# A change to a kernel

A Trainium2 kernel in raw Bass. Each change is traced through the code before it is run; then its result is given, and at the end why.

## The inputs

From the reference program:

~~~python
D_MODEL = 1024
BATCH = 1
SEQ = 256
DEPTH = 2
GRID_W = 64
CTX_LEN = 256
HEAD_DIM = 64
A_HEADS = 8
A_KV_HEADS = 2
A_GROUP = A_HEADS // A_KV_HEADS
B_HEADS = 4
C_GROUPS = 4
C_GROUP_DIM = 64
C_WIDTH = C_GROUPS * C_GROUP_DIM
POOL_WINDOWS = (2, 4, 8, 16)
NA_WIN_ROWS = 8
NA_WIN_COLS = 16
Q_BLOCK = 128
ROPE_THETA = 10000.0
AXIS_ROPE_DIM = HEAD_DIM // 2
N_BRANCHES = 3
D_FF = 2816
N_EXPERTS = 8
TOP_K = 2
D_FF_EXPERT = 3584
N_DENSE_LAYERS = (DEPTH + 1) // 2
N_MOE_LAYERS = DEPTH // 2
EPS = 1e-6
A_Q = A_HEADS * HEAD_DIM
A_KV = A_KV_HEADS * HEAD_DIM
B_W = B_HEADS * HEAD_DIM
IN_SPLITS = (A_Q, A_KV, A_KV, B_W, B_W, B_W, C_WIDTH, N_BRANCHES * D_MODEL)
IN_COLS = sum(IN_SPLITS)
kernel_name = "hybrid_parallel_gqa_natten_pool_moe_diffusion"
_drawn_inputs = setup_inputs
def setup_inputs(seed: int = 0) -> dict:
    key = jax.random.key(seed)
    ks = jax.random.split(key, 32)
    f32 = jnp.float32
    D = D_MODEL
    def nrm(k, shape, scale):
        return jax.random.normal(k, shape, f32) * scale
    return {
        "x": nrm(ks[0], (BATCH, SEQ, D), 1.0),
        "c": nrm(ks[1], (BATCH, D), 1.0),
        "ctx": nrm(ks[2], (BATCH, CTX_LEN, D), 1.0),
        "c_ctx": nrm(ks[3], (D,), 1.0),
        "w_mod": nrm(ks[4], (DEPTH, D, 6 * D), 0.5 * D ** -0.5),
        "b_mod": nrm(ks[5], (DEPTH, 6 * D), 0.02),
        "norm1_g": 1.0 + nrm(ks[6], (DEPTH, D), 0.02),
        "norm2_g": 1.0 + nrm(ks[7], (DEPTH, D), 0.02),
        "w_in": nrm(ks[8], (DEPTH, D, IN_COLS), D ** -0.5),
        "q_norm_g": 1.0 + nrm(ks[9], (DEPTH, HEAD_DIM), 0.02),
        "k_norm_g": 1.0 + nrm(ks[10], (DEPTH, HEAD_DIM), 0.02),
        "na_rel_bias": nrm(ks[11], (DEPTH, B_HEADS, 2 * NA_WIN_ROWS - 1, 2 * NA_WIN_COLS - 1), 0.5),
        "pool_w": nrm(ks[12], (DEPTH, C_GROUPS, C_GROUP_DIM, C_GROUP_DIM), C_GROUP_DIM ** -0.5),
        "pool_scale": 1.0 + nrm(ks[13], (DEPTH, C_WIDTH), 0.1),
        "w_branch_a": nrm(ks[14], (DEPTH, A_Q, D), A_Q ** -0.5),
        "w_branch_b": nrm(ks[15], (DEPTH, B_W, D), B_W ** -0.5),
        "w_branch_c": nrm(ks[16], (DEPTH, C_WIDTH, D), C_WIDTH ** -0.5),
        "w_out": nrm(ks[17], (DEPTH, D, D), D ** -0.5),
        "ffn_w1": nrm(ks[18], (N_DENSE_LAYERS, D, D_FF), D ** -0.5),
        "ffn_w3": nrm(ks[19], (N_DENSE_LAYERS, D, D_FF), D ** -0.5),
        "ffn_w2": nrm(ks[20], (N_DENSE_LAYERS, D_FF, D), D_FF ** -0.5),
        "router_w": nrm(ks[21], (N_MOE_LAYERS, D, N_EXPERTS), D ** -0.5),
        "router_b": nrm(ks[22], (N_MOE_LAYERS, N_EXPERTS), 0.01),
        "moe_w1": nrm(ks[23], (N_MOE_LAYERS, N_EXPERTS, D, D_FF_EXPERT), D ** -0.5),
        "moe_w3": nrm(ks[24], (N_MOE_LAYERS, N_EXPERTS, D, D_FF_EXPERT), D ** -0.5),
        "moe_w2": nrm(ks[25], (N_MOE_LAYERS, N_EXPERTS, D_FF_EXPERT, D), D_FF_EXPERT ** -0.5),
        "final_g": 1.0 + nrm(ks[26], (D,), 0.02),
    }
def setup_inputs(seed=0):
    import zlib
    import numpy as np
    out = dict(_drawn_inputs(seed))
    spreads = {}
    factors = {'norm1_g': 7.039,
     'norm2_g': 3.814,
     'q_norm_g': 8.0,
     'k_norm_g': 8.0,
     'na_rel_bias': 5.724,
     'router_b': 4.63,
     'final_g': 2.79}
    for name, (base, spread) in spreads.items():
        noise = np.random.default_rng([zlib.crc32(name.encode()), seed]).standard_normal(out[name].shape)
        drawn = base * np.exp(spread * noise) if base else spread * noise
        out[name] = __import__('jax').numpy.asarray(drawn.astype(out[name].dtype))
    for name, factor in factors.items():
        out[name] = (out[name] * factor).astype(out[name].dtype)
    return out
~~~

## The kernel

This version passes the check below. Parts that the changes do not touch are left out, as marked.

~~~python
from contextlib import ExitStack
import numpy as np
import concourse.bass as bass
from concourse import mybir
F32 = mybir.dt.float32
F32R = mybir.dt.float32r
I32 = mybir.dt.int32
ALU = mybir.AluOpType
ACT = mybir.ActivationFunctionType
AX = mybir.AxisListType.X
P = 128
D = 1024
DC = D // P
S = 256
T = 2 * S
CTX, LAT = 0, 1
DEPTH = 2
HD = 64
GRID_W = 64
# ... lines 20 to 26 left out
SLOTS = 96
PASSES = -(-S // SLOTS)
EPS = 1e-6
SLAB = 2048
RING = 3
MOE_RING = 14
BANKS = 5
# ... lines 34 to 44 stand in the diff
    for _l in range(DEPTH):
        VEC_COLS[_name, _l] = (_at, _at + _n)
        _at += _n
for _name, _n in (("final", DC), ("cond", 2 * DC), ("rw", DC * N_EXPERTS), ("rb", N_EXPERTS)):
    VEC_COLS[_name] = (_at, _at + _n)
    _at += _n
N_VEC = _at
W_IN_Q = (0, 1)
# ... lines 53 to 58 stand in the diff
def attention_steps(layer):
    return [(p, t) for p, (_, _, stream) in enumerate(attention_pairs(layer))
# ... lines 61 to 85 left out
def schedule():
    slabs, fills = [], []
    def mod(i):
        if i not in MOD_AT_START and i not in OUT_OF_RING:
            slabs.extend([("mod", 2 * i), ("mod", 2 * i + 1)])
        if i % 2 == 0:
            fills.append(("mod", i // 2))
    def turned_mod(g):
        fills.append(("turned_mod", g))
    def norm(key):
        fills.append(("stat", key))
    def last_blocks(key):
        for s in (CTX, LAT):
            for i, name in enumerate(LAST_BLOCKS[key]):
                fills.append(name + (s,))
                if (s, i) == (LAT, 0):
# ... lines 102 to 117 stand in the diff
            fills.append(("stat", (1, 1), LAT))
            fills.append(("in", 1, ("av", 0)))
            fills.extend(("in", 1, ("bk", m, LAT)) for m in range(2))
            fills.append(("in", 1, ("av", 1)))
        fills.extend(("in", layer, n) for n in names)
# ... lines 123 to 189 left out
SLABS, FILLS = schedule()
SPLITS = {k: n for n, k in enumerate(k for k in SLABS if is_split(k))}
OWN_PLACE = {("w1", 0, 0): 2, ("in", 1, W_IN_BK): 3, ("w3", 0, 0): 4, ("in", 1, W_IN_KV): 4}
IN_TURN = [k for k in SPLITS if k not in OWN_PLACE]
SPLIT_PLACE = {**{k: n % 2 for n, k in enumerate(IN_TURN)}, **OWN_PLACE}
def place_before(key):
    if key in OWN_PLACE or IN_TURN.index(key) < 2:
        return None
    return IN_TURN[IN_TURN.index(key) - 2]
SHARED = [("in", 0, 0), ("in", 0, 1), ("out", 0, 3), ("w2", 2, 3)]
SHARED += [("in", 1, s) for s in (1, W_IN_BQ, W_IN_BV, W_IN_U, *range(W_IN_GATE, 19))]
SHARED += [(kind, 1, j) for kind in ("proj", "out") for j in range(4)]
SHARED.sort(key=SPLITS.get)
def last_fill(slab):
    kind = slab[0]
    if kind == "in":
        _, layer, s = slab
# ... lines 207 to 215 left out
    elif kind in ("w1", "w3"):
# ... lines 217 to 232 left out
for _n in range(STEPS):
# ... lines 234 to 243 left out
def build(nc, a):
    with ExitStack() as ctx:
# ... lines 246 to 248 left out
        def sem(name):
            return ctx.enter_context(nc.semaphore(name))
        def psum(name, shape):
            return ctx.enter_context(nc.psum_tensor(name, shape, F32))
        ring = [at(f"slab{i}", 8 * i, [P, DC, 256]) for i in range(RING)]
# ... lines 254 to 260 stand in the diff
        Y_HI = at("Y_HI", 168, [P, DC, T], F32R)
        BK = at("BK", 72, [P, 2, T])
# ... lines 263 to 275 left out
        XT = at("XT", 116, [P, DC, T])
# ... lines 277 to 285 left out
        SQ_SUM, SQ = ({k: at(f"{n}{k[0]}{k[1]}", kb_ if k in ((0, 2), (1, 1)) else kb, [P, T])
# ... lines 287 to 296 left out
        CONST = at("CONST", 189, [P, N_CONST])
        VEC = at("VEC", 195, [P, N_VEC])
        kb = 195 + N_VEC * 4 / 1024
        small = {}
# ... lines 301 to 344 left out
        ident, ones, eps = const("ident"), const("ones"), const("eps")
        MOD = [small["mod0"], small["mod1"]]
        def mod_vec(layer, part, chunk, stream):
            col = (part * DC + chunk) * 2 + (1 - stream)
            return MOD[layer][:, col:col + 1]
        bank = [psum(f"bank{i}", [P, 512]) for i in range(BANKS)]
        turned_pair = psum("turned_pair", [P, 1024])
        turned = [turned_pair[:, 512 * i:512 * i + 512] for i in range(2)]
        pv_bank = psum("pv_bank", [P, 512])
# ... lines 354 to 359 stand in the diff
        side_in = [sem(f"side_in{i}") for i in range(2)]
        bcast_ready = {k: sem(f"bcast_ready{i}") for i, k in enumerate(((0, 1), (0, 2), (1, 1)))}
        hi_ready, lo_pool, lo_dve = sem("hi_ready"), sem("lo_pool"), sem("lo_dve")
# ... lines 363 to 375 left out
        sq_ready = {k: sem(f"sq_ready{i}") for i, k in enumerate(norms)}
        sq_summed = {k: sem(f"sq_summed{i}") for i, k in enumerate(norms)}
        stat_ready, final_rms, final_rrms = sem("stat_ready"), sem("final_rms"), sem("final_rrms")
        rrms_ready = {k: sem(f"rrms_ready{i}") for i, k in enumerate(norms)}
        tmp_ready = {k: sem(f"tmp_ready{i}") for i, k in enumerate(norms[0:3])}
# ... lines 381 to 383 left out
        h_lo_dve = {k: sem(f"h_lo_dve{i}") for i, k in enumerate(norms[0:3])}
        scale_ready = sem("scale_ready")
# ... lines 386 to 389 left out
        bias_in, bias_ready = [sem(f"bias_in{l}") for l in L], sem("bias_ready")
# ... lines 391 to 421 left out
        def wait_taken(eng, key):
            n = FILLS[key]
            eng.wait_ge(free[n % BANKS], n // BANKS + 1)
        def wait_mod(eng, i):
            if i % 2:
                wait_full(eng, ("mod", i // 2))
# ... lines 428 to 431 left out
        def wait_parts(eng, key):
            eng.wait_ge(lo_pool, SPLITS[key] + 1)
            if key in SHARED:
                eng.wait_ge(lo_dve, SHARED.index(key) + 1)
        def low_part(eng, engine, key, lo_col, hi_col, done):
            n, at = SPLITS[key], SLABS[key]
            eng.wait_ge(hi_ready, n + 1)
            eng.wait_ge(slab_in[at % RING], 16 * (at // RING + 1))
            raw, hi, lo = (t[:].rearrange("p k n -> p (k n)")[:, lo_col:hi_col]
# ... lines 441 to 448 stand in the diff
        LOW_BY_DVE = (0, 4)
        LOW_BY_POOL = (1, 2, 3, 5, 6, 7)
        def wait_first_h_low(eng, c):
            if c in LOW_BY_DVE:
                eng.wait_ge(h_lo_dve[0, 1], LOW_BY_DVE.index(c) + 1)
            else:
                eng.wait_ge(h_lo_ready, LOW_BY_POOL.index(c) + 1)
# ... lines 456 to 461 left out
        def root_col(layer, j, g, stream):
            tiles, first = (4, 2 * stream) if layer == 0 else (2, 0)
# ... lines 464 to 502 left out
        def _(sp):
            def slab_source(key):
# ... lines 505 to 513 left out
                _, part, i = key
# ... lines 515 to 517 left out
            def load_slab(n, key):
                if n >= RING:
                    before = order[n - RING]
                    if is_split(before):
                        wait_parts(sp, before)
                    else:
                        wait_mod(sp, before[1] // 2)
                dst = ring[n % RING].rearrange("p k n -> p (k n)")[:, 0:slab_size(key)]
# ... lines 526 to 533 stand in the diff
                    wait_full(sp, ("in", 0, ("u", 1)))
                else:
                    wait_mod(sp, OUT_OF_RING[n - 2])
                for m in range(2):
                    sp.dma_start(side_slab[2 * (n % 2) + m][:].rearrange("p k n -> p (k n)"), a["w_mod"][2 * i + m])\
# ... lines 539 to 541 left out
            def row_loads(n):
                if n == 4:
                    wait_full(sp, ("w3", 0, 0, 1, LAT))
                    sp.dma_start(COND_ROW[:].rearrange("p a n -> p (a n)"), a["cond_row"]).then_inc(cond_row_in, 16)
                for _ in range(ROW_LOADS.get(n, 0)):
                    r = next(row_at)
                    if r >= 3:
                        sp.wait_ge(rows_made, row_sums(r - 2))
                    sp.dma_start(row_slab[r % 3][:].rearrange("p a n -> p (a n)"), a["w_mod_rows"][r])\
                        .then_inc(row_in[r % 3], 16)
# ... lines 552 to 563 stand in the diff
                    sp.dma_start(BIAS[:].rearrange("p a h n -> p (a h n)"), a["rel_bias"][1]).then_inc(bias_in[1], 16)
                load_slab(n, order[n])
                if n >= ffn_at:
                    row_loads(n - ffn_at)
                if order[n][0] == "mod" and order[n][1] % 2 == 0:
# ... lines 569 to 585 left out
            def expert_rest(e, i):
                for k in range(MOE_RING, N_EXPERT_SLABS):
                    wait_slab_used(sp, k - MOE_RING, i)
# ... lines 589 to 594 left out
            wait_taken(sp, ("proj", 1, 3, 2, 1))
            for k in range(5):
                stream_load(k)
            for k in range(RING):
                wait_parts(sp, ("out", 1, 4 - RING + k))
                stream_load(5 + k)
            wait_full(sp, ("out", 1, 3, 1))
            for k in range(5 + RING, MOE_RING):
                stream_load(k)
            for k in range(MOE_RING, len(STREAM)):
                sp.wait_ge(slab_used, k - MOE_RING + 1)
# ... lines 606 to 609 left out
            def final(again):
                for c in (0, 6, 2, 4):
                    if c in LAST_CHUNKS:
                        sp.wait_ge(out_pool, 2 * again + 2)
                    else:
                        sp.wait_ge(out_ready, 6 * again + c + 2)
                    sp.dma_start(a["out"][:, S * c:S * (c + 2)], OUT[:, c:c + 2, :].rearrange("p k n -> p (k n)"))\
                        .then_inc(out_done, 16)
                if again:
                    sp.wait_ge(out_done, 16 * DC)
            most = most_tokens(sp)
            final(0)
            overflow_steps(sp, most, overflow, lambda: [sp.sem_inc(s, 16 * ROUNDS) for s in moe_in], final)
            sp.wait_ge(out_done, 16 * DC // 2)
        @block.gpsimd
        def _(pool):
# ... lines 626 to 634 stand in the diff
            def small_loads(layer):
                pool.dma_start(PW[:].rearrange("p a n -> p (a n)"), a["pool_w"][layer]).then_inc(pw_in, 16)
# ... lines 637 to 644 stand in the diff
                next_low_part()
            wait_full(pool, ("poolw", 0, 1))
            small_loads(1)
            for _ in range(W_IN_GATE + 2, W_IN_GATE + 20):
# ... lines 649 to 667 left out
            def final(again):
                pool.wait_ge(final_rrms, again + 1)
                for n, c in enumerate(LAST_CHUNKS):
                    pool.wait_ge(final_rms, 3 * again + n + 2)
                    nc.gpsimd.tensor_tensor(OUT[:, c, :], OUT[:, c, :], RINVF[:], ALU.mult).then_inc(out_pool, 1)
# ... lines 673 to 676 left out
        def _(pe):
            def fill(key):
                n = FILLS[key]
                if n >= BANKS:
                    pe.wait_ge(free[n % BANKS], n // BANKS)
                return bank[n % BANKS]
            def filled(ins, key):
                ins.then_inc(full[FILLS[key] % BANKS], 1)
            def slab(key):
                if is_split(key):
                    wait_parts(pe, key)
                    return w_hi[SPLIT_PLACE[key]], w_lo[SPLIT_PLACE[key]]
                n = SLABS[key]
                pe.wait_ge(slab_in[n % RING], 16 * (n // RING + 1))
                return (ring[n % RING],)
            mm = nc.tensor.matmul
# ... lines 693 to 710 left out
            def mod(i):
                key, second = ("mod", i // 2), i % 2
                out = acc(key) if second else fill(key)
                if i in MOD_AT_START:
                    w = start_slab[2 * i:2 * i + 2]
                    pe.wait_ge(start_in[i], 32)
                elif i in OUT_OF_RING:
                    n = OUT_OF_RING.index(i)
                    w = side_slab[2 * (n % 2):2 * (n % 2) + 2]
                    pe.wait_ge(side_in[n % 2], 32 * (n // 2 + 1))
                else:
                    w = [slab(("mod", 2 * i + n))[0] for n in range(2)]
                for k in range(DC):
                    at = 34 * k + 2 - 2 * second
                    for n in range(2):
                        q = 2 * n + k % 2
                        ins = mm(out[32 * q:32 * q + 32, 0:256], small["cond"][:, at:at + 32], w[n][:, k, :],
                                 start=k < 2 and not second, stop=k >= DC - 2 and second == 1)
                if second:
                    filled(ins, key)
                else:
# ... lines 732 to 739 stand in the diff
                    ins = mm(out[:, 8 * m:8 * m + 8], small["modrow"][:, row:row + P], const("fold"),
                             start=True, stop=True)
                filled(ins, ("turned_mod", g))
# ... lines 743 to 761 stand in the diff
                    ins = mm(out[:, P * t:P * t + P], small["rrms"][:, t:t + 1].to_broadcast([P, P]), ident,
                             start=True, stop=True)
                ins.then_inc(bcast_ready[key], 1)
            def stream_stat(key, s):
                out = fill(("stat", key, s))
                pe.wait_ge(sq_summed[key], DC - 1 + 4 * s)
# ... lines 768 to 790 left out
            def first_block(key, s, w, names):
                outs = [fill(name) for name in names]
# ... lines 793 to 841 left out
            def first_in_proj():
# ... lines 843 to 852 left out
                def by_token(name, w, tiles, c0, c1):
                    out = fill(("in", layer, name))
                    for n, t in enumerate(tiles):
                        ins = split_chain(out[:, n * (c1 - c0):(n + 1) * (c1 - c0)],
# ... lines 857 to 871 stand in the diff
                w = slab(("in", layer, W_IN_KV))
                for m in range(2):
                    by_token(("av", m), w, (2 * m, 2 * m + 1), 0, 256)
                w = slab(("in", layer, W_IN_BQ))
# ... lines 876 to 888 left out
                w = slab(("in", layer, W_IN_U))
                for m in range(2):
                    by_token(("u", m), w, (2 * m, 2 * m + 1), 0, 256)
# ... lines 892 to 897 stand in the diff
                             start=True, stop=True)
                filled(ins, ("qkstat", layer))
            def q_turn(layer):
                lo, hi = x_range(layer)
                out = fill(("qkturn", layer))
# ... lines 903 to 926 left out
            def attention(layer):
                pairs, steps = attention_pairs(layer), attention_steps(layer)
                c_lat = lat_col(layer)
                def scores(n):
# ... lines 931 to 934 left out
                    q, keys, _ = place(branch, j)
# ... lines 936 to 941 left out
                    outs = [fill(("score", layer, n, g)) for g in range(2)]
# ... lines 943 to 969 left out
                def values(p, n):
# ... lines 971 to 978 left out
                    tiles = 4 if stream == LAT else 2
# ... lines 980 to 1043 left out
            def out_proj(layer):
# ... lines 1045 to 1049 left out
                outs = [fill(("out", layer, 0, m)) for m in range(2)]
# ... lines 1051 to 1069 left out
            def feed_forward():
                done = 0
                for part, n in enumerate(PART_CHUNKS):
# ... lines 1073 to 1101 left out
                    outs = [fill(("down", part, 0, m)) for m in range(2)]
# ... lines 1103 to 1306 left out
                    scatter_quarter(n, gath[n % 2])
                pe.wait_ge(x_added, i * 4 + 4)
# ... lines 1309 to 1320 stand in the diff
                else:
                    first_in_proj()
# ... lines 1323 to 1351 left out
        def _(act):
            af = nc.scalar.activation
            hi_of = iter(SPLITS)
            def high_part():
                key = next(hi_of)
                act.wait_ge(slab_in[SLABS[key] % RING], 16 * (SLABS[key] // RING + 1))
                if place_before(key):
                    wait_full(act, last_fill(place_before(key)))
                elif key == ("w1", 0, 0):
                    for b in range(3):
                        for m in range(2):
                            wait_taken(act, ("proj", 0, 3, b, m))
                elif key == ("w3", 0, 0):
                    for b in range(3):
                        for m in range(2):
                            wait_full(act, ("proj", 0, 3, b, m))
                elif key in (("in", 1, W_IN_BK), ("in", 1, W_IN_KV)):
                    act.wait_ge(rows_made, row_sums(len(ROW_SLABS)))
                raw, hi = (t[:].rearrange("p k n -> p (k n)")[:, 0:slab_size(key)]
                           for t in (ring[SLABS[key] % RING], w_hi[SPLIT_PLACE[key]]))
                af(hi, raw, ACT.Copy).then_inc(hi_ready, 1)
            def squares(key, lo, hi, chunks, src_ready):
                if chunks[0] == 0 and key != (0, 1):
                    af(small["sqrt"][:], eps, ACT.Sqrt)
                for c in chunks:
# ... lines 1377 to 1383 stand in the diff
                    .then_inc(freed(("stat", key)), 1)
# ... lines 1385 to 1395 stand in the diff
                    af(H_FIRST[:, c % 4, S:T], TMP[:, c % 2, S:T], ACT.Identity, scale=scale[:, 2 * c:2 * c + 1],
                       bias=mod_vec(0, 0, c, LAT)).then_inc(h_ready, 1)
# ... lines 1398 to 1402 left out
            def norm_by_stream(key, after, names, between):
                layer, w = key
                part = 0 if w == 1 else 3
                def square(c, s):
                    i = LAST_BLOCKS[key].index(names[c])
                    wait_taken(act, LAST_BLOCKS[key][i] + (s,))
                    act.wait_ge(sq_summed[key], c - 2 + 4 * s)
                    af(sq_bank[c % 2][:, 0:S], XT[:, c, stream_cols(s)], ACT.Square).then_inc(sq_ready[key], 1)
# ... lines 1411 to 1470 left out
            def query_roots(layer):
# ... lines 1472 to 1474 left out
                af(small["qks"][:, 0:8 * tq].rearrange("p (j t c) -> p j t c", j=4, c=2), sums, ACT.Sqrt,
                   scale=1.0 / HD, bias=eps).then_inc(freed(("qkturn", layer)), 1)
# ... lines 1477 to 1524 left out
            def attention(layer):
                pairs, steps = attention_pairs(layer), attention_steps(layer)
                def exps(n):
# ... lines 1528 to 1532 left out
                    for g in range(2):
                        key = ("score", layer, n, g)
                        for qt in (t,) if stream == LAT else range(2):
# ... lines 1536 to 1538 left out
                            scale = small["qkr"][:, root:root + 1] if branch == "A" else 1.0
# ... lines 1540 to 1555 left out
                def result(p):
                    branch, j, stream = pairs[p]
                    chunk = j if branch == "A" else 4 + j
# ... lines 1559 to 1621 left out
            def feed_forward():
                before = None
                q = 0
                for part, n in enumerate(PART_CHUNKS):
                    for s in range(n // 2):
# ... lines 1627 to 1634 left out
                        before = ("w3", part, s)
# ... lines 1636 to 1650 left out
            def gathered_out(made, j, place, experts, src):
                act.wait_ge(gathered, made)
                rows = src[:, 0:2 * experts * SLOTS].rearrange("p (c e n) -> p c e n", c=2, e=experts)
                for c in range(2):
                    k = 2 * j + c
                    ins = af(HE[:, place:place + experts, k, :], rows[:, c], ACT.Identity,
                             scale=small["scale2"][:, 2 * k:2 * k + 1], bias=mod_vec(1, 3, k, LAT))
# ... lines 1658 to 1761 left out
            act.wait_ge(scale_ready, 4)
# ... lines 1763 to 1768 left out
            def final(again):
                for c in range(DC):
                    act.wait_ge(x_added, 4 * N_EXPERTS * PASSES if again else 4 * (N_EXPERTS - 1) + c // 2 + 1)
                    af(SQF[:, c, :], XT[:, c, S:T], ACT.Square).then_inc(sqf_ready, 1)
                lo = VEC_COLS["final"][0]
                act.wait_ge(stat_ready, again + 1)
                af(RMSF[:], up[0][:, 0:S], ACT.Sqrt, scale=1.0 / D, bias=eps).then_inc(final_rms, 1)
                for c in LAST_CHUNKS:
                    af(OUT[:, c, :], XT[:, c, S:T], ACT.Copy, scale=VEC[:, lo + c:lo + c + 1]).then_inc(final_rms, 1)
# ... lines 1778 to 1782 left out
        def _(dve):
# ... lines 1784 to 1789 left out
            def mod(i):
                if i % 2 == 0:
                    return
                key, row = ("mod", i // 2), 256 * (i // 2 % 2)
                wait_full(dve, key)
                v.tensor_copy(small["modrow"][:, row:row + 256], acc(key)[:, 0:256]).then_inc(freed(key), 1)
            def turned_mod(g):
# ... lines 1797 to 1811 stand in the diff
                    wait_taken(dve, ("turned_mod", 6 * layer + part))
                else:
                    dve.wait_ge(row_parts_made, 2 if w == 1 else 3)
                streams = 1 if (layer, w) == (1, 2) else 2
                lo = VEC_COLS[f"g{w}", layer][0]
                g = VEC[:, lo:lo + DC].unsqueeze(2).to_broadcast([P, DC, streams])
                v.scalar_tensor_tensor(
                    small[f"scale{w}"][:].rearrange("p (a b) -> p a b", b=2)[:, :, 0:streams],
                    MOD[layer][:, 16 * part:16 * part + 16].rearrange("p (a b) -> p a b", b=2)[:, :, 0:streams],
                    1.0, g, ALU.add, ALU.mult).then_inc(scale_ready, 1)
            def row_rrms(key, tiles):
                wait_taken(dve, ("stat", key))
                v.reciprocal(small["rrms"][:, 0:tiles], small["rms"][:, 0:tiles]).then_inc(rrms_ready[key], 1)
            def router():
                g = VEC[:, VEC_COLS["rw"][0]:VEC_COLS["rw"][1]].rearrange("p (k e) -> p k e", k=DC)
                scales = small["scale2"][:].rearrange("p (k s) -> p k s", s=2)[:, :, 0:1]
                dve.wait_ge(scale_ready, 4)
# ... lines 1829 to 1832 left out
            def router_bias():
                key = ("router_bias",)
                wait_full(dve, key)
                v.tensor_tensor(small["router_bias"][:], acc(key)[:, 0:N_EXPERTS], vec("rb"), ALU.add)\
                    .then_inc(freed(key), 1)
# ... lines 1838 to 1843 stand in the diff
                    if c >= 2:
                        dve.wait_ge(h_ready, c - 1)
                        dve.wait_ge(h_ctx_ready, c - 1)
                    v.tensor_tensor(TMP[:, c % 2, :], XT[:, c, :], turned[0][:], ALU.mult).then_inc(tmp_ready[key], 1)
                def h_ctx(c):
# ... lines 1849 to 1851 left out
                    scale = small["scale1"]
                    v.tensor_scalar(H_FIRST[:, c % 4, 0:S], TMP[:, c % 2, 0:S], scale[:, 2 * c + 1:2 * c + 2],
                                    mod_vec(0, 0, c, CTX), ALU.mult, ALU.add)\
                        .then_inc(h_ctx_ready, 1)
                def h_low(c):
# ... lines 1857 to 1875 stand in the diff
                n = hi - lo
                if c > 1:
                    dve.wait_ge(sq_summed[key], c - 1)
                total = SQ_SUM[key][:, 0:n]
                v.tensor_tensor(total, SQ[key][:, 0:n] if c == 1 else total, sq_bank[c % 2][:, 0:n], ALU.add)\
                    .then_inc(sq_summed[key], 1)
# ... lines 1882 to 1894 left out
            def half_sum(key, c, s):
                dve.wait_ge(sq_ready[key], 4 * s + c + 1)
                dve.wait_ge(sq_summed[key], 4 * s + c - 1)
                total = SQ_SUM[key][:, stream_cols(s)]
                v.tensor_tensor(total, total, sq_bank[c % 2][:, 0:S], ALU.add).then_inc(sq_summed[key], 1)
            def residuals_by_stream(part, names, key, shared):
# ... lines 1901 to 1906 left out
                def scaled(c, s):
                    wait_taken(dve, names[c] if c < 4 else names[c] + (s,))
                    dve.wait_ge(bcast_ready[key], s + 1)
                    if c >= 4:
                        wait_h_low(dve, key, c - 4, s)
                    v.scalar_tensor_tensor(H_NEW[:, c % 4, stream_cols(s)], XT[:, c, stream_cols(s)],
                                           scales[:, 2 * c + 1 - s:2 * c + 2 - s], bcast_bank[s][:, 0:S],
                                           ALU.mult, ALU.mult).then_inc(tmp_ready[key], 1)
# ... lines 1915 to 1988 left out
            def low_half(key):
                low_part(dve, v, key, 0, dve_cols(key), lo_dve)
            def bias(layer):
                dve.wait_ge(bias_in[layer], 16)
                dve.wait_ge(consts_in, 16)
                for qt in range(2):
                    view = BIAS[:, qt, :, :].rearrange("p h (r c) -> p (h r) c", c=GRID_W)
                    v.tensor_tensor(view, view, const("wmask").unsqueeze(1).to_broadcast([P, 16, GRID_W]), ALU.add)\
                        .then_inc(bias_ready, 1)
            def qk_norm(layer):
                lo, hi = x_range(layer)
                cols = 8 * (4 if layer == 0 else 2)
                q_lo = VEC_COLS["gq", layer][0]
# ... lines 2002 to 2004 left out
                for j in range(4):
                    dve.wait_ge(qk_sq[layer], j + 1)
                    q = QK[:, j, 0:hi - lo]
                    v.tensor_scalar(q, q, small["gq8"][:, 0:1], None, ALU.mult).then_inc(q_gained[layer], 1)
# ... lines 2009 to 2028 left out
            def k_norm(layer):
                for m in range(2):
                    dve.wait_ge(k_sq, 2 * layer + m + 1)
                    v.tensor_reduce(small["k_sums"][:, 4 * m:4 * m + 4],
                                    K_TOK_SQ[:, 2 * m:2 * m + 2, :].rearrange("p t (g n) -> p (t g) n", g=2), AX,
                                    ALU.add).then_inc(k_summed, 1)
# ... lines 2035 to 2046 left out
                link(v.tensor_tensor(x, x, const("cos"), ALU.mult))
# ... lines 2048 to 2160 left out
            def mod_rows(n):
                for _ in range(n):
# ... lines 2163 to 2183 left out
                    if (group, i) in ((5, 3), (7, 3), (11, 3)):
                        dve.wait_ge(rows_made, row_sums(r + 1))
                        first = {5: 5, 7: 0, 11: 2}[group]
                        chunks = DC * (part + 1 - first)
# ... lines 2188 to 2233 left out
                    ins = v.scalar_tensor_tensor(lg[:, t, :], acc(("fold",))[:, N_EXPERTS * t:N_EXPERTS * t + N_EXPERTS],
                                                 small["rrms"][:, t:t + 1], small["router_bias"][:], ALU.mult, ALU.add)
# ... lines 2236 to 2282 left out
            def onehot(experts, again=0):
                iota = const("iota")[:, SLOTS * again:SLOTS * (again + 1)]
# ... lines 2285 to 2288 left out
            def weighted(e, again=0):
                iota = const("iota")[:, SLOTS * again:SLOTS * (again + 1)]
# ... lines 2291 to 2369 left out
            def expert(e, i, again):
# ... lines 2371 to 2378 left out
                token_low_parts(i)
                for n in range(4):
# ... lines 2381 to 2391 stand in the diff
                else:
                    first_norm()
# ... lines 2394 to 2415 left out
            def final(again):
# ... lines 2417 to 2420 left out
                for c in range(LAST_CHUNKS[0]):
                    v.scalar_tensor_tensor(OUT[:, c, :], XT[:, c, S:T], VEC[:, lo + c:lo + c + 1], RINVF[:],
                                           ALU.mult, ALU.mult).then_inc(out_ready, 1)
            final(0)
            overflow_steps(dve, most, expert, skip, final)
def constants():
    c = np.zeros((P, N_CONST), np.float32)
    def put(name, value):
        lo, hi = CONST_COLS[name]
# ... lines 2430 to 2434 left out
    perm = np.zeros((P, P))
    perm[partner, p] = 1.0
# ... lines 2437 to 2491 left out
    for part, n in enumerate(PART_CHUNKS):
# ... lines 2493 to 2502 left out
        lo, hi = VEC_COLS[name]
# ... lines 2504 to 2541 left out
~~~

## The check

Each version is built for the chip and then run in the instruction-level simulator with its race detector on. The run must end, and the outputs must be finite and agree with the reference within bounds. A version can fail by a data race, a semaphore race, a deadlock, NaN or inf, wrong values, a read of memory that it has not written, or a refusal by the build. The simulator fills memory that was never written with NaN and refuses most reads of bytes that still belong to an earlier tile.

## Change 1, to the kernel above

~~~diff
--- before.py
+++ after.py
@@ -34,11 +34,12 @@
 MASKED = -1e30
 CONST_COLS = {}
 _at = 0
-for _name, _n in (("ident", P), ("ones", P), ("perm", P), ("before", P), ("blk2", 32), ("cos", S), ("sin", S),
-                  ("wmask", GRID_W), ("iota", PASSES * SLOTS), ("lower", 64), ("eps", 1), ("fold", 8), ("pick", 8)):
+for _name, _n in (("ident", P), ("ones", P), ("eps", 1), ("fold", 8), ("perm", P), ("before", P), ("blk2", 32), ("cos", S),
+                  ("sin", S), ("wmask", GRID_W), ("iota", PASSES * SLOTS), ("lower", 64), ("pick", 8)):
     CONST_COLS[_name] = (_at, _at + _n)
     _at += _n
 N_CONST = _at
+N_FIRST_CONST = CONST_COLS["perm"][0]
 VEC_COLS = {}
 _at = 0
 for _name, _n in (("bmod", 48), ("g1", DC), ("g2", DC), ("gq", 1), ("gk", 1), ("pscale", 2)):
@@ -53,6 +54,7 @@
 W_IN_KV, W_IN_BQ, W_IN_BK, W_IN_BV, W_IN_U, W_IN_GATE = 2, 3, 4, 5, 6, 7
 MOD_PAIRS = 24
 MOD_AT_START = range(4)
+START_PAIRS = (0, 2, 1, 3)
 def attention_pairs(layer):
     streams = (LAT, CTX) if layer == 0 else (LAT,)
     return [(b, j, s) for b, n in (("A", 4), ("B", 2)) for j in range(n) for s in streams]
@@ -102,16 +104,17 @@
                     fills.append(("stat", key, CTX))
     mod(0)
     mod(1)
+    norm((0, 1))
     turned_mod(0)
-    norm((0, 1))
     mod(2)
     mod(3)
-    turned_mod(1)
     for layer in range(DEPTH):
         for s in IN_ORDER[layer]:
             slabs.append(("in", layer, s))
         names = [("q", j) for j in range(4)]
         if layer == 0:
+            fills.extend(("in", 0, names.pop(0)) for _ in range(2))
+            turned_mod(1)
             names += [("av", m) for m in range(2)]
         else:
             fills.extend(("in", 1, ("bk", m, CTX)) for m in range(2))
@@ -254,7 +257,7 @@
         w_hi = [at(f"w_hi{i}", kb, [P, DC, 256], F32R) for i, kb in enumerate((24, 32, 64, 148, 168))]
         w_lo = [at(f"w_lo{i}", kb, [P, DC, 256], F32R) for i, kb in enumerate((40, 48, 56, 156, 176))]
         start_slab = [at(f"start_slab{i}", kb, [P, DC, 256]) for i, kb in
-                      enumerate((56, 64, 72, 80, 88, 100, 148, 156))]
+                      enumerate((56, 64, 72, 80, 88, 108, 148, 156))]
         side_slab = [at(f"side_slab{i}", 24 + 8 * i, [P, DC, 256]) for i in range(4)]
         Y = at("Y", 56, [P, DC, T])
         Y_LO = at("Y_LO", 56, [P, DC, T], F32R)
@@ -354,6 +357,7 @@
         sq_bank = [turned[1], pv_bank]
         bcast_bank = [turned[0], pv_bank]
         consts_in, vecs_in, x_in = sem("consts_in"), sem("vecs_in"), sem("x_in")
+        rest_of_consts_in, scale_half = sem("rest_of_consts_in"), sem("scale_half")
         pool_in = [sem(f"pool_in{l}") for l in range(DEPTH)]
         slab_in = [sem(f"slab_in{i}") for i in range(RING)]
         start_in = [sem(f"start_in{i}") for i in MOD_AT_START]
@@ -441,8 +445,6 @@
                            for t in (ring[at % RING], w_hi[SPLIT_PLACE[key]], w_lo[SPLIT_PLACE[key]]))
             engine.tensor_tensor(lo, raw, hi.bitcast(F32), ALU.subtract).then_inc(done, 1)
         def dve_cols(key):
-            if key == ("in", 0, 1):
-                return 15 * SLAB // 16
             return slab_size(key) // 2 if key in SHARED else 0
         def slab_size(key):
             return PART_CHUNKS[key[1]] * 256 if key[0] == "w2" else SLAB
@@ -526,8 +528,9 @@
                 sp.dma_start(dst, slab_source(key)).then_inc(slab_in[n % RING], 16)
             order = list(SLABS)
             def start_mod(i):
-                for n in (2 * i, 2 * i + 1):
-                    sp.dma_start(start_slab[n][:].rearrange("p k n -> p (k n)"), a["w_mod"][n]).then_inc(start_in[i], 16)
+                for m in range(2):
+                    sp.dma_start(start_slab[2 * i + m][:].rearrange("p k n -> p (k n)"),
+                                 a["w_mod"][2 * START_PAIRS[i] + m]).then_inc(start_in[i], 16)
             def side_load(i):
                 n = OUT_OF_RING.index(i)
                 if n < 2:
@@ -552,12 +555,15 @@
             sp.dma_start(VEC[:], a["vecs"]).then_inc(vecs_in, 16)
             start_mod(0)
             sp.dma_start(XT[:].rearrange("p k n -> p (k n)"), a["xt"]).then_inc(x_in, 16)
-            sp.dma_start(CONST[:], a["consts"]).then_inc(consts_in, 16)
+            sp.dma_start(CONST[:, 0:N_FIRST_CONST], a["consts"][:, 0:N_FIRST_CONST]).then_inc(consts_in, 16)
             start_mod(1)
+            load_slab(0, order[0])
             start_mod(2)
-            load_slab(0, order[0])
             start_mod(3)
             for n in range(1, len(order)):
+                if n == RING:
+                    sp.dma_start(CONST[:, N_FIRST_CONST:N_CONST], a["consts"][:, N_FIRST_CONST:N_CONST])\
+                        .then_inc(rest_of_consts_in, 16)
                 if order[n] == ("in", 1, W_IN_BV):
                     wait_full(sp, last_fill(("in", 1, W_IN_BK)))
                     sp.dma_start(POOL[:].rearrange("p a g n -> p (a g n)"), a["pool_mat"]).then_inc(pool_in[1], 16)
@@ -626,9 +632,12 @@
             lo_of = iter(SPLITS)
             def next_low_part():
                 key = next(lo_of)
-                low_part(pool, nc.gpsimd, key, dve_cols(key), slab_size(key), lo_pool)
-            def h_low_parts():
-                for c in LOW_BY_POOL:
+                if key == ("in", 0, 0):
+                    low_part(pool, nc.gpsimd, key, 0, slab_size(key) - dve_cols(key), lo_pool)
+                else:
+                    low_part(pool, nc.gpsimd, key, dve_cols(key), slab_size(key), lo_pool)
+            def h_low_parts(chunks):
+                for c in chunks:
                     pool.wait_ge(h_hi_ready[0, 1], c + 1)
                     nc.gpsimd.tensor_tensor(H_LO[:, c, :], H_FIRST[:, c % 4, :], H_HI[:, c, :].bitcast(F32),
                                             ALU.subtract).then_inc(h_lo_ready, 1)
@@ -637,8 +646,9 @@
                 if layer == 0:
                     pool.dma_start(BIAS[:].rearrange("p a h n -> p (a h n)"), a["rel_bias"][0]).then_inc(bias_in[0], 16)
             next_low_part()
-            h_low_parts()
+            h_low_parts(LOW_BY_POOL[0:3])
             next_low_part()
+            h_low_parts(LOW_BY_POOL[3:])
             pool.dma_start(POOL[:].rearrange("p a g n -> p (a g n)"), a["pool_mat"]).then_inc(pool_in[0], 16)
             small_loads(0)
             for _ in range(2, W_IN_GATE + 2):
@@ -732,8 +742,6 @@
                     ins.then_inc(first_pair_made, 1)
             def turned_mod(g):
                 out = fill(("turned_mod", g))
-                if g == 0:
-                    pe.wait_ge(consts_in, 16)
                 wait_taken(pe, ("mod", g))
                 for m in range(2):
                     row = 256 * (g % 2) + P * m
@@ -743,19 +751,16 @@
             def beside(out, n, cols=512):
                 for _ in range(n):
                     mm(out[:, 0:cols], ident, CONST[:, 0:cols], start=True, stop=True)
-            BESIDE = 4
             BESIDE_GATHER = 2
             def first_norm():
                 key, tiles = (0, 1), T // P
                 out = fill(("stat", key))
-                pe.wait_ge(sq_summed[key], DC - 2)
+                pe.wait_ge(consts_in, 16)
+                pe.wait_ge(sq_summed[key], DC - 1)
                 for t in range(tiles):
-                    mm(out[:, t:t + 1], SQ_SUM[key][:, P * t:P * t + P], ones[:, 0:1], start=t == 0, stop=False)
-                pe.wait_ge(sq_ready[key], DC)
-                for t in range(tiles):
-                    ins = mm(out[:, t:t + 1], SQ[key][:, P * t:P * t + P], ones[:, 0:1], start=False,
-                             stop=t == tiles - 1)
+                    ins = mm(out[:, t:t + 1], SQ_SUM[key][:, P * t:P * t + P], ones[:, 0:1], start=True, stop=True)
                 filled(ins, ("stat", key))
+                turned_mod(0)
                 out = turned[0]
                 pe.wait_ge(rrms_ready[key], 1)
                 for t in range(tiles):
@@ -857,15 +862,25 @@
                                           [(piece(h, ALL, k, slice(P * t, P * t + P)),
                                             piece(w, ALL, k, slice(c0, c1))) for k in range(DC)])
                     filled(ins, ("in", layer, name))
-                w = slab(("in", 0, 0))
-                outs = [(("q", m), w, m, fill(("in", 0, ("q", m)))) for m in range(2)]
+                key = ("in", 0, 0)
+                w = w_hi[SPLIT_PLACE[key]], w_lo[SPLIT_PLACE[key]]
+                mod(2)
+                outs = [(("q", m), m, fill(("in", 0, ("q", m)))) for m in range(2)]
                 for k in range(DC):
                     wait_first_h_low(pe, k)
-                    for name, w, m, out in outs:
+                    if k == 0:
+                        pe.wait_ge(lo_pool, SPLITS[key] + 1)
+                    if k == DC // 2:
+                        pe.wait_ge(lo_dve, SHARED.index(key) + 1)
+                    for name, m, out in outs:
                         ins = products(out[:, 0:hi - lo], piece(w, ALL, k, slice(P * m, P * m + P)),
                                        piece(h, ALL, k, slice(lo, hi)), k == 0, k == DC - 1)
                         if k == DC - 1:
                             filled(ins, ("in", layer, name))
+                    if k == 0:
+                        mod(3)
+                    if k == 1:
+                        turned_mod(1)
                 w = slab(("in", 0, 1))
                 for m in range(2):
                     by_feature(("q", 2 + m), w, m, lo, hi)
@@ -892,6 +907,8 @@
             def qk_stat(layer):
                 lo, hi = x_range(layer)
                 out = fill(("qkstat", layer))
+                if layer == 0:
+                    pe.wait_ge(rest_of_consts_in, 16)
                 pe.wait_ge(qk_sq[layer], 4)
                 for j in range(4):
                     ins = mm(out[32 * j:32 * j + 32, 0:hi - lo], const("blk2"), QK_SQ[:, j, 0:hi - lo],
@@ -1309,12 +1326,7 @@
             pe.wait_ge(cond_ready, 1)
             mod(0)
             mod(1)
-            turned_mod(0)
             first_norm()
-            mod(2)
-            mod(3)
-            turned_mod(1)
-            beside(pv_bank, BESIDE)
             for layer in L:
                 if layer:
                     second_in_proj()
@@ -1377,7 +1389,7 @@
                     src_ready(c)
                     if c >= 2:
                         act.wait_ge(sq_summed[key], max(1, c - 2))
-                    af((sq_bank[c % 2] if 0 < c < DC - 1 else SQ[key])[:, 0:hi - lo], XT[:, c, lo:hi], ACT.Square).then_inc(sq_ready[key], 1)
+                    af((sq_bank[c % 2] if 0 < c < DC - (key != (0, 1)) else SQ[key])[:, 0:hi - lo], XT[:, c, lo:hi], ACT.Square).then_inc(sq_ready[key], 1)
             def row_roots(key, tiles):
                 wait_full(act, ("stat", key))
                 af(small["rms"][:, 0:tiles], acc(("stat", key))[:, 0:tiles], ACT.Sqrt, scale=1.0 / D, bias=eps)\
@@ -1385,11 +1397,13 @@
             def first_norm():
                 key = (0, 1)
                 af(small["sqrt"][:], eps, ACT.Sqrt)
+                high_part()
                 row_roots(key, T // P)
-                high_part()
                 scale = small["scale1"]
-                act.wait_ge(scale_ready, 1)
+                act.wait_ge(scale_half, 1)
                 for c in range(DC):
+                    if c == DC // 2:
+                        act.wait_ge(scale_ready, 1)
                     act.wait_ge(tmp_ready[key], c + 1)
                     if c >= 4:
                         wait_first_h_low(act, c - 4)
@@ -1797,15 +1811,24 @@
                 key = ("turned_mod", g)
                 wait_full(dve, key)
                 layer, part = divmod(g, 6)
-                lo = VEC_COLS["bmod", layer][0] + 8 * part
                 for q in range(2):
+                    chunk = DC * q + 4 * part if g < 2 else DC * part + 4 * q
+                    lo = VEC_COLS["bmod", layer][0] + chunk
                     src = acc(key)[:, 0:16].rearrange("p (m a s r) -> p a s m r", m=2, a=2, s=2)[:, q]
-                    b = VEC[:, lo + 4 * q:lo + 4 * q + 4].rearrange("p (s m) -> p s m", s=2).unsqueeze(3)\
-                        .to_broadcast([P, 2, 2, 2])
-                    c = 16 * part + 8 * q
+                    b = VEC[:, lo:lo + 4].rearrange("p (s m) -> p s m", s=2).unsqueeze(3).to_broadcast([P, 2, 2, 2])
+                    c = 2 * chunk
                     ins = v.tensor_tensor(MOD[layer][:, c:c + 8].rearrange("p (s m r) -> p s m r", s=2, m=2),
                                           src, b, ALU.add)
                 ins.then_inc(freed(key), 1)
+            def first_scale(g):
+                wait_taken(dve, ("turned_mod", g))
+                lo = VEC_COLS["g1", 0][0] + 4 * g
+                gain = VEC[:, lo:lo + 4].unsqueeze(2).to_broadcast([P, 4, 2])
+                v.scalar_tensor_tensor(
+                    small["scale1"][:, 8 * g:8 * g + 8].rearrange("p (a b) -> p a b", b=2),
+                    MOD[0][:, 16 + 8 * g:16 + 8 * g + 8].rearrange("p (a b) -> p a b", b=2),
+                    1.0, gain, ALU.add, ALU.mult).then_inc(scale_ready if g else scale_half, 1)
+                dve.wait_ge(scale_ready if g else scale_half, 1)
             def scale(layer, w):
                 part = 1 if w == 1 else 4
                 if 6 * layer + part < MOD_GROUPS:
@@ -1838,6 +1861,8 @@
             def first_norm():
                 key, layer, w = (0, 1), 0, 1
                 row_rrms(key, T // P)
+                turned_mod(0)
+                first_scale(0)
                 mod(2)
                 dve.wait_ge(bcast_ready[key], 1)
                 def scaled(c):
@@ -1857,19 +1882,22 @@
                     dve.wait_ge(h_hi_ready[key], c + 1)
                     v.tensor_tensor(H_LO[:, c, :], H_FIRST[:, c % 4, :], H_HI[:, c, :].bitcast(F32),
                                     ALU.subtract).then_inc(h_lo_dve[key], 1)
+                first, n = ("in", 0, 0), slab_size(("in", 0, 0))
                 scaled(0)
-                scaled(1)
-                low_part(dve, v, ("in", 0, 0), 0, dve_cols(("in", 0, 0)), lo_dve)
-                mod(3)
-                turned_mod(1)
-                scale(0, 1)
-                dve.wait_ge(scale_ready, 1)
                 for c in range(DC):
                     h_ctx(c)
-                    if c + 1 < DC and c:
+                    if c < 4:
                         scaled(c + 1)
+                    elif c + 2 < DC:
+                        scaled(c + 2)
                     if c in LOW_BY_DVE:
                         h_low(c)
+                    if c == 3:
+                        scaled(5)
+                        low_part(dve, v, first, n - dve_cols(first), n, lo_dve)
+                        mod(3)
+                        turned_mod(1)
+                        first_scale(1)
                 low_part(dve, v, ("in", 0, 1), 0, dve_cols(("in", 0, 1)), lo_dve)
             def sum_squares(key, lo, hi, c):
                 dve.wait_ge(sq_ready[key], c + 1)
@@ -2381,11 +2409,10 @@
                     add_quarter(n, 4 * i + n + 1, gath[n % 2])
             v.memset(small["cond"][:], 0.0).then_inc(cond_zeroed, 1)
             dve.wait_ge(vecs_in, 16)
-            for c in range(1, DC - 1):
+            for c in range(1, DC):
                 sum_squares((0, 1), 0, T, c)
             mod(0)
             mod(1)
-            turned_mod(0)
             for layer in L:
                 if layer:
                     second_in_proj()
~~~

### Trace

1. The hunks in order.
- Constants: "eps" and "fold" move up; `N_FIRST_CONST` = 128+128+1+8 = 265.
- `START_PAIRS = (0, 2, 1, 3)`.
- `schedule()`: fills reordered, two q fills placed before `turned_mod(1)`.
- `start_slab5` moves from 100 to 108 KiB.
- Semaphores `rest_of_consts_in` and `scale_half` are added.
- `dve_cols` loses its 15/16 case.
- SP: start loads permuted, CONST split in two DMAs, slab 0 issued earlier.
- Pool: low parts reordered.
- PE: `first_norm`, `turned_mod` and `first_in_proj` are interleaved; `qk_stat` gains a wait; `beside` in the norm goes.
- ACT: square 7 goes to a PSUM bank, `high_part` moves up, wait on `scale_half`.
- DVE: MOD columns remapped, `first_scale` added, loop reordered, seven sums instead of six.

2. Do the permuted pairs land in the right MOD columns? `start_slab[2*i+m]` gets `w_mod[2*START_PAIRS[i]+m]`, so fill ("mod",0) holds pairs 0 and 2, and ("mod",1) holds 1 and 3. A pair is four chunks. DVE uses `chunk = DC*q + 4*part if g < 2`: g=0 gives 0 and 8; g=1 gives 4 and 12. Pair 2 is scale chunks 0..3, at global chunk 8; pair 3 is 12. `c = 2*chunk` agrees with `mod_vec`'s `(part*DC+chunk)*2`. The bias offset uses the same chunk. `first_scale(g)` reads MOD 16+8g..24+8g and gains 4g..4g+4, and writes scale1 8g..8g+8. For g≥2 the old formula results. Values agree.

3. Does the PE's fill order match FILLS? FILLS: mod0=0, stat=1, turned0=2, mod1=3, q0=4, q1=5, turned1=6, q2=7, q3=8. The PE issues mod(0), mod(1), stat, turned_mod(0), mod(2), q0, q1, mod(3) after k=0, turned_mod(1) after k=1, then q2. Banks are 0,1,2,3,4,0,1,2,3. q1 waits free[0]≥1, given by DVE `mod(1)`. turned1 waits free[1]≥1, given by ACT `row_roots`. q2 waits free[2]≥1, given by DVE `turned_mod(0)`. The generator pops q0 and q1 before `names` is extended, so no fill is doubled.

4. Do the interleaved matmuls disturb open groups? q0 and q1 are open in banks 4 and 0; mod(3) accumulates in bank 3 and turned1 starts in bank 1. The Trainium skill's PSUM page confines a starting matmul's bit-clearing to its own bank and quadrants, so the open groups keep their bits. The stat fill now uses four single `start=True, stop=True` matmuls on distinct columns. Clearing touches bits and not data, so the earlier columns survive.

5. Squares: for (0,1), `0 < c < DC - 0` puts c=1..7 in `sq_bank[c%2]`, and only c=0 in SQ. ACT at c=7 waits sq_summed≥5, which means c=5's use of pv_bank has been summed; c=6 waits ≥4, the c=4 use of turned[1]. DVE sums c=1..7, so `sq_summed` reaches 7 and the PE's wait for `DC - 1` = 7 is met. SQ_SUM then holds all eight squares. The PE's bcast writes turned[0], another bank than turned[1].

6. Is there a wait cycle around `turned_mod(1)`? DVE trips: scaled(0); c=0: h_ctx(0), scaled(1), h_low(0). c=1, 2: h_ctx, scaled(2), scaled(3). c=3: h_ctx(3), scaled(4), scaled(5), low_part, mod(3), turned_mod(1), first_scale(1). scaled(5) needs h_ready≥4 and h_ctx_ready≥4; ACT reaches chunk 3 on `scale_half` alone, since it waits `scale_ready` only at c=4. DVE mod(3) needs the PE past k=0: that needs h_low(0) (done at c=0) and lo_pool≥1. The PE's turned_mod(1) follows k=1, which needs Pool's low chunk 1; Pool does it from `LOW_BY_POOL[0:3]` right after its first low part, on h_hi_ready≥2. So the PE gets through without chunk 4. c=4: h_ctx(4), scaled(6), h_low(4); c=5: h_ctx(5), scaled(7); c=6, 7: h_ctx alone. Chunks 0..7 come once each and in order, as `tmp_ready` needs.

7. Pool's second low part waits hi_ready≥2, and ACT's second `high_part` call is in left-out lines. Even if it follows the whole ACT loop, chunks 4..7 need lows 0..3 only (`wait_first_h_low(act, c - 4)`), and Pool has done 1, 2, 3 first. No cycle arises.

8. Split of slab 0: Pool covers columns 0..1024 and DVE 1024..2048. In `[P, DC, 256]` that is k=0..3 and k=4..7. The PE waits lo_pool at k=0 and lo_dve at k=4. w_hi is ordered through low_part's hi_ready wait. Slab (0,1) is Pool 1024..2048 and DVE 0..1024, and DVE's increments follow SHARED order, 1 then 2. SP's reload of ring slot 0 waits both parts.

9. Do the start slabs live too long? mod(2) and mod(3) now run beside the H writes, reading 88, 108 and 148–164 KiB. 108+8 = 116 meets XT's start exactly. The addresses of H_HI, H_LO, H_FIRST and TMP are left out, so overlap cannot be ruled out from print. Pool's later DMAs into the region follow the last low chunks. Those follow `scale_ready`, which follows the PE's mod(3), so those DMAs are ordered.

10. Split constants: the PE waits consts_in before ones, fold and ident, all below 265; ACT's eps is there too. blk2 waits `rest_of_consts_in` in `qk_stat(0)`. SP issues the rest at n=3 before any blocking slab wait, so it arrives. The weak place is DVE's `bias(layer)`: it waits `consts_in` and reads `const("wmask")`, now in the second DMA. DVE has no wait of its own on the rest. It is ordered if `bias(0)` follows a DVE wait on PE work after `qk_stat(0)`; the call site is left out. cos is used in the rotation, whose call is also left out; if it works on q after normalization, it stands behind the PE's qkstat. No printed line shows bias(0) running ahead of that.

11. scale_ready: first_scale(1) replaces scale(0,1), one increment each, so later thresholds such as 4 still count. ACT's reads of MOD chunks 0..3 are disjoint from turned_mod(1)'s columns 8..16 and 24..32.

12. Weighing: the printed counts, banks and columns all close, and no cycle is found. The riskiest new access is DVE's `wmask` read behind `consts_in` alone; if it fails, it is a data race with the second CONST DMA. Next comes memory overlap of the later-lived start slabs. For the other reads of the second part of `CONST` the closing line is `pe.wait_ge(rest_of_consts_in, 16)`. The forecast is a pass, with the race as the main alternative.

Verdict before the run: it passes the check (chance of passing: 66 in 100).

### Result

The version failed with a data race.

~~~text
RaceCondition: Single-core race (core 0)
READ(CONST_119) without proper synchronization with prior op WRITE(CONST_119) that updates rest_of_consts_in to 16, but this READ only waited on rest_of_consts_in >= 0. The prior op is SDMA packets on HWDGE queue of SP (qSPDynamicHW) engines 0,1,2,3,4,5,6,7,8,9,10,11,12,13,14,15 (#14 on engine 0).
Prior Instruction I-208 :  SP DMACopy out=[dt.float32@CONST_119_set+265:[[1489, 128], [1, 1224]]] in=[dt.float32@in_consts_set+265:[[1489, 128], [1, 1224]]] queue=qSPDynamicHW mode=Copy oob_is_err=True cce_op=AluOpType.bypass single_packet=False ant_dge_precooked=True  update:S[rest_of_consts_in]+=16
Current Instruction I-21896 : DVE TensorTensor wait:S[consts_in]>=16 out=[dt.float32@BIAS_93_set:[[2048, 128], [1, 1024]]] in=[dt.float32@BIAS_93_set:[[2048, 128], [1, 1024]], dt.float32@CONST_119_set+1065:[[1489, 128], [0, 16], [1, 64]]] op=AluOpType.add  update:S[bias_ready]++1
~~~

## Trying a fix

Step 10 named it: DVE's `bias(layer)` waits `consts_in`, while I-21896 reads `CONST` from column 1065, `wmask`, which I-208 writes from column 265 under `rest_of_consts_in`. The wait must name that semaphore; at the reader it also covers DVE's later reads of the second part.

~~~diff
--- before.py
+++ after.py
@@ -2019,5 +2019,5 @@
             def bias(layer):
                 dve.wait_ge(bias_in[layer], 16)
-                dve.wait_ge(consts_in, 16)
+                dve.wait_ge(rest_of_consts_in, 16)
                 for qt in range(2):
                     view = BIAS[:, qt, :, :].rearrange("p h (r c) -> p (h r) c", c=GRID_W)
~~~

The add then starts only when all 16 increments of the second `CONST` load have arrived. SP issues that load at `n == RING`, before the first ring reload can block, so no cycle arises. The dropped wait on `consts_in` is covered through `rrms_ready` and the PE's own wait. The remaining risk is a left-out reader of `perm`, `cos` or `sin` that runs earlier, or an overlap of the start slabs that the race hid. Chance of passing: 82 in 100.

The patched version passed the check.

The run confirms that with the wait on `rest_of_consts_in` the check finds no fault; the patched version was not run on a chip. The patch cures the race and keeps the split. The forecast's link is misnamed: DVE itself raises `rrms_ready`. What covers the dropped wait is `wait_taken(dve, ("stat", key))` and `dve.wait_ge(bcast_ready[key], 1)`, both behind the PE's `pe.wait_ge(consts_in, 16)`.

## Why change 1 failed

The Trainium skill's DMA page states that only the full 16 shows that a DMA's data has landed, and that two DMAs through the same engine are not ordered. Before the change one DMA carried all of `CONST`, so the old wait covered the mask too. A chip is exposed as well: an early read would put stale mask values into `BIAS`. The load is issued early, so timing may often hide it.

The trace in hindsight. Step 10 reached the pair, said "DVE has no wait of its own on the rest", and then let it go with "No printed line shows bias(0) running ahead of that." That closes a suspicion on an absence. Safety needs a line that orders the read after the DMA, and none was found: the only wait that the change adds on the second DMA is the PE's in `qk_stat`. It was assumed that DVE would have inherited that wait from some PE result before `bias(0)`.

Neither of the waits printed in `bias` depends on the second DMA: `bias_in[0]` is raised by Pool's load of `rel_bias`, and the other was the guard that the split emptied.

Step 12 rightly named this read as the riskiest and its race as the main alternative, yet still forecast a pass. The PE's wait that it offers for the other accesses orders DVE only behind a PE result of `qk_stat`. The check finds no fault in those accesses once the patched version has the wait in `bias`, which also orders whatever DVE reads after it.

To carry over. When one load is split in two with a second semaphore, list every reader of the moved columns and check that each waits, itself or through a chain of other waits, on the semaphore of the DMA that now writes them. A wait kept on the old semaphore no longer covers them.
